# A change to a kernel

A Trainium2 kernel in raw Bass. Each change is traced through the code before it is run; then its result is given, and at the end why.

## The inputs

From the reference program:

~~~python
D_MODEL = 1024
BATCH = 1
SEQ = 256
DEPTH = 2
MOBA_HEAD_DIM = 128
MOBA_HEADS = D_MODEL // (2 * MOBA_HEAD_DIM)
MOBA_BLOCK = 256
MOBA_TOPK = 3
MOBA_QBLOCK = 32
GLA_DV = 128
GLA_HEADS = D_MODEL // (2 * GLA_DV)
GLA_DK = GLA_DV // 2
GLA_GATE_RANK = 16
GLA_GATE_NORM = 16.0
GLA_CHUNK = 64
GDN_DK = 128
GDN_DV = 128
GDN_HEADS = D_MODEL // GDN_DV
GDN_CONV = 4
GDN_CHUNK = 64
RPE_BUCKETS = 32
RPE_MAX_DIST = 2048
N_EXPERTS = 64
TOP_K = 6
N_GROUPS = 8
TOPK_GROUPS = 4
D_EXPERT = 256
D_SHARED = 256
ROUTED_SCALE = 2.5
MOE_BLOCK = 128
DEEPNORM_ALPHA = float((2 * DEPTH) ** 0.25)
DEEPNORM_BETA = float((8 * DEPTH) ** -0.25)
LN_EPS = 1e-5
NORM_EPS = 1e-6
N_EVEN = (DEPTH + 1) // 2
N_ODD = DEPTH // 2
MOBA_W = MOBA_HEADS * MOBA_HEAD_DIM
GLA_QK_W = GLA_HEADS * GLA_DK
GLA_V_W = GLA_HEADS * GLA_DV
EVEN_SPLITS = (MOBA_W, MOBA_W, MOBA_W, GLA_QK_W, GLA_QK_W, GLA_V_W, GLA_V_W, GLA_GATE_RANK)
EVEN_IN = sum(EVEN_SPLITS)
EVEN_MIX = MOBA_W + GLA_V_W
GRID_W = 64
def setup_inputs(seed=0):
    out = dict(first_inputs(seed))
    for name, value in second_inputs(seed + 1).items():
        if name != "x":
            out[name + "_2"] = value
    return out
def setup_inputs(seed=0):
    import zlib
    import numpy as np
    out = dict(_drawn_inputs(seed))
    spreads = {}
    factors = {'rpe_bias': 4.466,
     'ev_gk_w2': 4.68,
     'ev_gk_b': 8.0,
     'ev_norm': 8.0,
     'od_a_log': 3.877,
     'od_dt_bias': 3.18,
     'od_norm': 21.715,
     'ctx_2': 5.701,
     'b_mod_2': 5.454,
     'pool_scale_2': 5.573,
     'q_norm_g_2': 8.0,
     'k_norm_g_2': 8.0,
     'hy_conv_b_2': 8.0,
     'hy_b1_2': 8.0,
     'hy_b2_2': 5.433,
     'hy_freq_2': 8.0}
    for name, (base, spread) in spreads.items():
        noise = np.random.default_rng([zlib.crc32(name.encode()), seed]).standard_normal(out[name].shape)
        drawn = base * np.exp(spread * noise) if base else spread * noise
        out[name] = jnp.asarray(drawn.astype(out[name].dtype))
    for name, factor in factors.items():
        out[name] = (out[name] * factor).astype(out[name].dtype)
    return out
~~~

## The kernel

This version passes the check below. Parts that the changes do not touch are left out, as marked.

~~~python
import math
from contextlib import ExitStack
import numpy as np
import concourse.bass as bass
from concourse import mybir
F32 = mybir.dt.float32
ACT = mybir.ActivationFunctionType
ALU = mybir.AluOpType
AX = mybir.AxisListType
D = 1024
T = 256
NE = 64
ALPHA = float(4 ** 0.25)
STOP = None
CAP = 64
R0, R1 = 3, 1
def shape_constants():
    p = np.arange(128)
    blk = {}
    blk["ident"] = np.eye(128)
    blk["flip"] = np.eye(128)[::-1]
    blk["ones"] = np.ones((128, 128))
    same = (p[:, None] // 64) == (p[None, :] // 64)
    blk["incl"] = (same & (p[:, None] <= p[None, :])).astype(float)
    blk["after"] = (same & (p[:, None] > p[None, :])).astype(float)
    blk["same"] = same.astype(float)
    blk["before"] = (p[:, None] < p[None, :]).astype(float)
    blk["pick"] = (p[:, None] % 32 == np.arange(2)[None, :]).astype(float)
    blk["iota"] = np.broadcast_to(np.arange(64), (128, 64))
    lv = []
    for b in (1, 2, 4, 8, 16, 32):
        pair = (p[:, None] // (2 * b)) == (p[None, :] // (2 * b))
        lv.append(pair & (p[:, None] % (2 * b) >= b) & (p[None, :] % (2 * b) < b))
    blk["level"] = np.stack(lv, 1).reshape(128, -1).astype(float)
    rot = np.zeros((128, 128))
# ... lines 36 to 82 left out
    rs = np.ones((128, 512))
    rs[:, ::64] = 0.0
    blk["rset"] = rs
    eps = np.zeros((128, 4))
# ... lines 87 to 99 left out
class Queue:
    def __init__(self, sem):
        self.sem, self.n, self.ops, self.seen = sem, 0, [], {}
    def wait(self, *toks):
        for t in toks:
            if t is None:
                continue
            if isinstance(t, list):
                self.wait(*t)
                continue
            s, v = t
            if self.seen.get(s.name, 0) < v:
                self.seen[s.name] = v
                self.ops.append(lambda e, s=s, v=v: e.wait_ge(s, v))
    def do(self, fn, *toks, inc=True):
        self.wait(*toks)
        if not inc:
            self.ops.append(fn)
            return None
        self.n += 1
        self.ops.append(lambda e, s=self.sem: fn(e).then_inc(s, 1))
        return (self.sem, self.n)
    def last(self):
        return (self.sem, self.n)
    def enter(self, sem):
        self.kept = (self.sem, self.n, self.ops, dict(self.seen))
        self.sem, self.n, self.ops = sem, 0, []
    def leave(self, flag):
        body = self.ops
        self.sem, self.n, self.ops, self.seen = self.kept
        self.ops.append((flag, body))
    def emit(self, e):
        for n, op in enumerate(self.ops):
            if isinstance(op, tuple):
                flag, body = op
                reg = e.alloc_register(f"flag{n}_{self.sem.name}")
                e.reg_load(reg, flag)
                with e.If_ne(reg, 0):
                    for o in body:
                        o(e)
            else:
                op(e)
class Ring:
    def __init__(self, ids):
        self.ids, self.at = list(ids), 0
        self.free = {i: [] for i in ids}
    def take(self):
        i = self.ids[self.at % len(self.ids)]
        self.at += 1
        return i, self.free[i]
    def rel(self, i, *toks):
        self.free[i] = list(toks)
def build(nc, A, out, at, lo):
    ctx = ExitStack()
    with ctx:
        def sb(name, shape, dt=F32):
            return ctx.enter_context(nc.sbuf_tensor(name, shape, dt))
        def sem(name):
            return ctx.enter_context(nc.semaphore(name))
        pe, act, dve, pool, sp = (Queue(sem("s_" + n)) for n in ("pe", "act", "dve", "pool", "sp"))
        dcount = {}
        def dma(q, dst, src, s, *toks):
            dcount[s.name] = dcount.get(s.name, 0) + 16
            q.wait(*toks)
            q.ops.append(lambda e: e.dma_start(dst, src).then_inc(s, 16))
            return (s, dcount[s.name])
        NS = 6
# ... lines 167 to 171 left out
        xT = sb("xT", [128, 8, T])
        hT = sb("hT", [128, 8, T])
        slab = sb("slab", [128, 9, 2048])
        ps = [ctx.enter_context(nc.psum_tensor(f"ps{i}", [128, 512], F32)) for i in range(8)]
        pr = Ring(range(8))
        def C(name):
            c0, n = at[name]
            return cst[:, c0:c0 + n]
        ident, flip, ones = C("ident"), C("flip"), C("ones")
        eps5, eps6 = C("eps")[:, 0:1], C("eps")[:, 1:2]
        one_c = C("eps")[:, 2:3]
        def S(i, *dims):
            v = slab[:, i, :]
            if len(dims) == 1:
                return v[:, 0:dims[0]]
            if len(dims) == 2:
                return v[:, 0:dims[0] * dims[1]].rearrange("p (a b) -> p a b", b=dims[1])
            return v[:, 0:dims[0] * dims[1] * dims[2]].rearrange("p (a b c) -> p a b c", b=dims[1], c=dims[2])
        def bc(v, n):
            return v.unsqueeze(1).broadcast_to([v.shape[0], n, v.shape[1]])
        def inner(v, n):
            return v.unsqueeze(2).broadcast_to([v.shape[0], v.shape[1], n])
        def mm(o, lhsT, rhs, start, stop, *toks, inc=False, skip=False):
            return pe.do(lambda e: e.matmul(o, lhsT, rhs, start=start, stop=stop, skip_group_check=skip),
                         *toks, inc=inc)
        def tr(o, i, *toks, inc=False):
            n = i.shape[0]
            return pe.do(lambda e: e.transpose(o, i, ident[0:n, 0:n]), *toks, inc=inc)
        def afn(o, i, fn, *toks, scale=1.0, bias=0.0, acc=None):
            return act.do(lambda e: e.activation(o, i, fn, bias=bias, scale=scale, accum_out=acc), *toks)
        def tt(q, o, a, b, op, *toks):
            return q.do(lambda e: e.tensor_tensor(o, a, b, op), *toks)
        def ts(q, o, a, s1, s2, op0, op1, *toks):
            if s2 is None:
                return q.do(lambda e: e.tensor_scalar(o, a, s1, None, op0), *toks)
            return q.do(lambda e: e.tensor_scalar(o, a, s1, s2, op0, op1), *toks)
        def stt(o, a, s, b, op0, op1, *toks):
            return dve.do(lambda e: e.scalar_tensor_tensor(o, a, s, b, op0, op1), *toks)
        def copy(o, i, *toks):
            return dve.do(lambda e: e.tensor_copy(o, i), *toks)
        fill_rate = [0]
        def meet():
            all_ = [q.last() for q in (pe, act, dve, pool)]
            fill(fill_rate[0])
            for q in (pe, act, dve, pool):
                q.wait(*all_)
            return all_
        class Unit:
            pass
        def unit(src, a, b):
            u = Unit()
            u.i, free = wr.take()
            u.v = wplace(u.i)[:, 0:a * b].rearrange("p (a b) -> p a b", b=b)
            u.tok = dma(sp, u.v, src, (wsec[-1] if wsec else wsem)[u.i], *free)
            return u
        def wplace(i):
            return wbuf[:, i, :] if i < NS else (slab[:, 7, :], slab[:, 8, :],
                                                 wP[:, :, :].rearrange("p a b -> p (a b)"))[i - NS]
        def pair_unit(g, u_, k0):
            u = Unit()
            u.i, free = wr.take()
            u.v = wplace(u.i).rearrange("p (k n) -> p k n", n=512)
            for half, w in ((0, g), (1, u_)):
                u.tok = dma(sp, u.v[:, :, half * 256:half * 256 + 256],
                            w.rearrange("(p k) n -> p k n", k=8)[:, k0:k0 + 4, :], wsem[u.i], *free)
            return u
        def cols(w, c0, n):
            return unit(w.rearrange("(p k) n -> p k n", k=8)[:, :, c0:c0 + n], 8, n)
        def rows(w, k0):
            return unit(w.rearrange("(k p) n -> p k n", p=128)[:, k0:k0 + 2, :], 2, w.shape[1])
        def proj_f(w, c0, n, rhs, evac, *ready):
            u = cols(w, c0, n)
            b, free = pr.take()
            pe.wait(u.tok, free, *ready)
            for m in range((n + 127) // 128):
                mc = min(128, n - m * 128)
                for k in range(8):
                    t = mm(ps[b][0:mc, m * 256:(m + 1) * 256], u.v[:, k, m * 128:m * 128 + mc], rhs[:, k, :],
                           k == 0, k == 7, inc=(k == 7))
            wr.rel(u.i, t)
            pr.rel(b, evac(ps[b], t))
        def proj_t(w, c0, n, lhs, evac, *ready):
            u = cols(w, c0, n)
            b, free = pr.take()
            pe.wait(u.tok, free, *ready)
            for m in range(2):
                for k in range(8):
                    t = mm(ps[b][:, m * 256:m * 256 + n], lhs[:, k, m * 128:(m + 1) * 128], u.v[:, k, :],
                           k == 0, k == 7, inc=(k == 7))
            wr.rel(u.i, t)
            pr.rel(b, evac(ps[b], t))
        YB = (4, 5, 6, 7)
        def Y(j):
            return ps[YB[j // 2]][:, (j % 2) * 256:(j % 2) * 256 + 256]
        def down(u, rhs, first, last, *ready):
            pe.wait(u.tok, *ready)
            t = None
            for kk in range(2):
                for j in range(8):
                    fin = kk == 1 and j == 7
                    t = mm(Y(j), u.v[:, kk, j::8], rhs[kk], first and kk == 0 and j % 2 == 0,
                           last and kk == 1 and j % 2 == 1, inc=fin, skip=True)
            wr.rel(u.i, t)
            return t
        def take_y():
            toks = []
            for b in YB:
                toks += pr.free[b]
            pr.ids, pr.at = [0, 1, 2, 3], 0
            return toks
        def give_y(tok):
            for b in YB:
                pr.rel(b, tok)
            pr.ids, pr.at = list(range(8)), 0
# ... lines 286 to 297 left out
        vec = sb("vec", [128, 21, 8])
        small = {}
        def vload(i, src, n=1):
            if n == 1:
                return dma(pool, vec[:, i, :], src.rearrange("(p k) -> p k", k=8), s_sm)
            return dma(pool, vec[:, i:i + n, :], src.rearrange("s (p k) -> p s k", k=8), s_sm)
# ... lines 304 to 320 left out
        def srow(name, src):
            n = src.shape[0]
            place[name] = row[0]
            dma(pool, stage[row[0]:row[0] + n, 1, :], src, s_sm)
            row[0] += n
# ... lines 326 to 352 left out
        t_sm = dma(pool, adt[:, 1, :], A["od_dt_bias"].broadcast_to([128, 8]), s_sm)
        def vc(i, j):
            return vec[:, i, j:j + 1]
        def cv1(name, j=0):
            r = place[name] + j
            return colv[:, 1, r:r + 1]
        pe.wait(t_in, t_sm)
        b, free = pr.take()
        tr(ps[b][:, 0:96], stage[0:96, 0, :])
# ... lines 362 to 366 left out
        pr.rel(b, t_cols)
        def to_features(src, dst, tok):
            last = None
            for k2 in range(4):
                b, free = pr.take()
                pe.wait(free, tok)
                for kk in range(2):
                    for m in range(2):
# ... lines 375 to 385 left out
        mods = sb("mods", [128, 18, 8])
# ... lines 387 to 391 left out
        m_done = {}
        def half_section(w, s, half, base, ctx_too=False):
            def first():
                wv = w.rearrange("(p k) n -> p k n", k=8)
# ... lines 396 to 399 left out
                for q in range(2):
                    pe.wait(us[q].tok)
                    for i in range(4):
                        t = mm(ps[b][32 * i:32 * i + 32, :], cz[:, 0 if base < 12 else 1, 4 * q + i, :],
# ... lines 404 to 427 left out
        for l in range(2):
            for s_ in range(6):
                for hf in range(2):
                    tasks.append(half_section(A["ada_w"][l], s_, hf, 6 * l))
        for l in range(2):
            for s_ in range(3):
                for hf in range(2):
                    tasks.append(half_section(A["w_mod_2"][l], s_, hf, 12 + 3 * l, l == 0 and s_ < 2))
        t_left = [len(tasks)]
        def fill(n):
            for _ in range(n):
                if tasks:
                    f, g = tasks.pop(0)
                    later.append((g, f()))
                if len(later) > 1 or (later and not tasks):
                    g, x = later.pop(0)
                    g(*x)
        def fill_to(n):
            while len(tasks) > n:
                fill(1)
            while later:
                g, x = later.pop(0)
                g(*x)
            return dve.last()
        def mc(base, s, j):
            return mods[:, base + s, j:j + 1]
        def scale_shift(dst, src, g, bcol, *toks):
            for j in range(8):
                t = ts(dve, dst[:, j, :], src[:, j, :], g(j), bcol(j), ALU.mult, ALU.add, *toks)
            return t
        def col_sum(src, n, scale_tok, *toks):
            b, free = pr.take()
            pe.wait(free, *toks)
            for k in range(n):
                t = mm(ps[b][:, 0:256], ones, src[:, k, :], k == 0, k == n - 1, inc=(k == n - 1))
            return b, t
        rs_t = sb("rs_t", [128, 2, 512])
        eps_a = {1e-5: eps5, 1e-6: eps6}
        def rsqrt(o, tmp, src, scale, eps, *toks):
            t = afn(tmp, src, ACT.Ln, *toks, scale=scale, bias=eps_a[eps])
            return afn(o, tmp, ACT.Exp, t, scale=-0.5)
        def norm_to(dst, src, sq, eps, tok, mean=True):
            rs = rs_t[:, 0, 0:256]
            if mean:
                b, t = col_sum(src, 8, None, tok)
                t = ts(dve, rs_t[:, 1, 256:512], ps[b][:, 0:256], 1.0 / D, None, ALU.mult, None, t)
                pr.rel(b, t)
                tok = tt(dve, src, src, bc(rs_t[:, 1, 256:512], 8), ALU.subtract, t)
            t = afn(sq, src, ACT.Square, tok)
            b, t = col_sum(sq, 8, None, t)
            t = rsqrt(rs, rs_t[:, 1, 0:256], ps[b][:, 0:256], 1.0 / D, eps, t)
            pr.rel(b, t)
            return tt(dve, dst, src, bc(rs, 8), ALU.mult, t, tok)
        def residual(base, gsec, t_y, vi, l, hbase, hsec):
            u, sq = S(8, 8, 256), S(7, 8, 256)
            meet()
            t = ts(dve, u, xT[:, :, :], ALPHA, None, ALU.mult, None)
            for j in range(8):
                t = stt(u[:, j, :], Y(j), mc(base, gsec, j), u[:, j, :], ALU.mult, ALU.add, t_y, t)
            give_y(t)
            t = norm_to(u, u, sq, 1e-5, t)
            t = scale_shift(xT, u, lambda j: vc(vi + l, j), lambda j: vc(vi + 2 + l, j), t)
            if hbase is not None:
                t = scale_shift(hT, xT, lambda j: mc(hbase, hsec + 1, j), lambda j: mc(hbase, hsec, j), t)
            return t
        def out_proj(w, src, *ready):
            toks = take_y()
            for q in range(4):
                u = rows(w, 2 * q)
                t = down(u, [src[:, 2 * q, :], src[:, 2 * q + 1, :]], q == 0, q == 3, toks, *ready)
            return t
        rtS = sb("rtS", [128, 2, 66])
        rtG = sb("rtG", [128, 2, 12])
        rt8 = sb("rt8", [128, 2, 8, 8])
        rtm = S(6, 768).rearrange("p (a m e) -> p a m e", a=6, m=2)
        wT = rs_t[0:64, 0, 0:256]
        wov = rtm[:, 5, :, :]
        hid = S(0, 8, 256).rearrange("p (h m) n -> p h m n", m=2)
        hsg = S(1, 2, 256)
        flags = sb("flags", [1, 2], mybir.dt.int32)
        t_sent = pool.do(lambda e: e.memset(rtS[:, :, :], -2e38))
        t_sent = pool.do(lambda e: e.memset(rtG[:, :, :], -2e38), t_sent)
        def route(l, t_h):
            b, free = pr.take()
            u = cols(A["moe_router_w"][l], 0, 64)
            pe.wait(free, t_h, u.tok)
            for m in range(2):
                for k in range(8):
# ... lines 516 to 518 left out
            lg = ps[b][:, 0:128].rearrange("p (m e) -> p m e", m=2)
            sc, sel, gm, wk = rtm[:, 0, :, :], rtm[:, 1, :, :], rtm[:, 2, :, 0:8], rtm[:, 3, :, :]
            t = afn(sc, lg, ACT.Exp, t, scale=-1.0)
            pr.rel(b, t)
            t = ts(dve, sc, sc, 1.0, None, ALU.add, None, t)
            t = dve.do(lambda e: e.reciprocal(sc, sc), t)
            t = tt(dve, sel, sc, bc(rtb[:, l, :], 2), ALU.add, t)
            for m in range(2):
                for g in range(8):
# ... lines 528 to 584 left out
        def moe_rest(l):
# ... lines 586 to 610 left out
            for e in range(NE + 1):
                if e < NE:
# ... lines 613 to 621 left out
                    for m in range(2):
                        b, free = gu.take()
                        pe.wait(ug.tok, uu.tok, free)
                        for half, u in ((0, ug), (1, uu)):
                            for k in range(8):
# ... lines 627 to 649 left out
        def moe(l, t_h):
# ... lines 651 to 667 left out
            for m in range(2):
                b, free = pr.take()
                pe.wait(ug.tok, uu.tok, free)
                for half, u in ((0, ug), (1, uu)):
                    for k in range(8):
# ... lines 673 to 686 left out
            P = [pm[:, i, :].rearrange("p (m n) -> p m n", m=2) for i in range(2)]
            PW = [pm[:, 2 + i, :].rearrange("p (m n) -> p m n", m=2) for i in range(2)]
# ... lines 689 to 693 left out
            NG, NP = NE // 4, NE // 2
# ... lines 695 to 733 left out
            def scatter(q):
                pe.wait(t_S[q])
                for j in range(8):
                    t = mm(Y(j), ys[:, q % 2, j::8], tp[:, q % 2, 256:512], False, q == NP - 1 and j % 2 == 1,
                           inc=(j == 7), skip=True)
                return t
# ... lines 740 to 743 left out
            for q in range(NP):
# ... lines 745 to 755 left out
                for k in range(8):
                    k0 = k // 4 * 4
                    for i, e in enumerate(es):
                        u = us[(e, k0)]
                        if k == k0:
                            pe.wait(u.tok)
                        fin = k % 4 == 3
                        t = mm(ps[b][64 * i:64 * i + 64, :], xg[g % 2][:, k, o + 64 * i:o + 64 * i + 64],
# ... lines 764 to 784 left out
                for half in range(2):
                    b, free = pr.take()
                    pe.wait(free, t_t)
                    for kk in range(2):
                        for i in range(2):
                            pe.wait(ud[i].tok)
                            fin = kk == 1
                            t = mm(ps[b][64 * i:64 * i + 64, :],
# ... lines 793 to 804 left out
        scr = nc.dram_tensor("scr_tab", [4, 512], F32, kind="Internal")
        s_tab = sem("s_tab")
        stat = sb("stat", [128, 4, 16])
        def softmax_T(score_b, n, col, t_s, dst):
            pass
        def even_mixer(t_h):
# ... lines 811 to 819 left out
            P = S(5, 8, 256)
            PT = S(6, 8, 256)
            def to(dst, scale=1.0, a=True, n=512):
                def ev(p, t):
                    if a:
                        return afn(dst, p[:, 0:n], ACT.Copy, t, scale=scale)
                    return ts(dve, dst, p[:, 0:n], scale, None, ALU.mult, None, t)
                return ev
            def flat(v):
                return v.rearrange("p a b -> p (a b)")
            b, free = pr.take()
# ... lines 831 to 842 left out
            def to_t(dst, i):
                def ev(p, t):
                    return copy(dst[:, :, 256 * i:256 * i + 256], p[:, :].rearrange("p (m n) -> p m n", m=2), t)
                return ev
# ... lines 847 to 941 left out
            for c in range(4):
# ... lines 943 to 949 left out
                if c:
                    for h in (0, 2, 1, 3):
                        po, j = (h % 2) * 64, h // 2
                        t = mm(ps[b][:, h * 64:h * 64 + 64], st[po:po + 64, j, :],
                               qe[po:po + 64, j, c * 64:c * 64 + 64], False, True, t if h < 2 else None,
                               inc=(h >= 2), skip=True)
                t_o = afn(oT[:, :, c * 64:c * 64 + 64], ps[b][:, 0:256].rearrange("p (h i) -> p h i", h=4),
                          ACT.Copy, t)
                pr.rel(b, t_o)
                if c < 3:
# ... lines 960 to 966 left out
                    for j in range(2):
                        u = ps[b][:, j * 128:j * 128 + 128]
                        if c == 0:
                            t1 = copy(st[:, j, :], u, t)
                        else:
                            t1 = stt(st[:, j, :], st[:, j, :], dl[:, j * 4 + c:j * 4 + c + 1], u, ALU.mult,
                                     ALU.add, t)
                    pr.rel(b, t1)
            t = gated_norm(oT, gg, mix[:, 4:8, :], 4, cv1("evn"), t_o)
            meet()
            return out_proj(A["ev_w_out"][0], mix, t)
        def gated_norm(oT, gate, dst, n, wcol, tok):
            sq = S(8, 8, 256)
            t_s = afn(gate[:, 0:n, :], gate[:, 0:n, :], ACT.Silu, tok)
            t = afn(sq[:, 0:n, :], oT, ACT.Square, tok, t_s)
            for i in range(n // 2):
                b, free = pr.take()
                t1 = mm(ps[b][:, :], ones, sq[:, 2 * i:2 * i + 2, :], True, True, free, t, inc=True)
                r = sq[:, 2 * i:2 * i + 2, :].rearrange("p a b -> p (a b)")
                t2 = rsqrt(r, rs_t[:, i % 2, :], ps[b][:, :], 1.0 / 128, 1e-6, t1, dve.last())
                pr.rel(b, t2)
            t = stt(dst, oT, wcol, sq[:, 0:n, :], ALU.mult, ALU.mult, t2, t_cols)
            return tt(dve, dst, dst, gate[:, 0:n, :], ALU.mult, t, t_s)
        raw = misc[:, 0:3 * 518].rearrange("p (r m n) -> p r m n", r=3, m=2)
        gds = sb("gds", [128, 16, 16])
        t_raw = pool.do(lambda e: e.memset(raw[:, :, :, 0:3], 0.0))
        def delta_mixer(t_h):
            w = A["od_w_in"][0]
            qT, kT, vT, gate = S(0, 8, 256), S(1, 8, 256), S(2, 8, 256), S(3, 8, 256)
            rr = Ring(range(3))
            def flat(v):
                return v.rearrange("p a b -> p (a b)")
            ba = gds[:, 0:4, :].rearrange("p a b -> p (a b)")[:, 0:32].rearrange("p (m n) -> p m n", m=2)
            proj_t(w, 4096, 16, hT, lambda p, t: copy(ba, p[:, :].rearrange("p (m n) -> p m n", m=2)[:, :, 0:16], t),
                   t_h)
            be = gds[:, 4, :].rearrange("p (m n) -> p m n", m=2)
            gg = gds[:, 5, :].rearrange("p (m n) -> p m n", m=2)
            tz = gds[:, 6, :].rearrange("p (m n) -> p m n", m=2)
            ea = gds[:, 7, 0:8]
            t = afn(be, ba[:, :, 0:8], ACT.Exp, dve.last(), scale=-1.0)
            t = ts(dve, be, be, 1.0, None, ALU.add, None, t)
            t = dve.do(lambda e: e.reciprocal(be, be), t)
            t = tt(dve, gg, ba[:, :, 8:16], bc(adt[:, 1, :], 2), ALU.add, t)
            t = afn(tz, gg, ACT.Abs, t)
            t = afn(tz, tz, ACT.Exp, t, scale=-1.0)
            s1 = gds[:, 12, :].rearrange("p (m n) -> p m n", m=2)
            s2 = gds[:, 13, :].rearrange("p (m n) -> p m n", m=2)
            qq = gds[:, 14, :].rearrange("p (m n) -> p m n", m=2)
            t = ts(dve, s1, tz, 2.0, None, ALU.add, None, t)
            t = dve.do(lambda e: e.reciprocal(s1, s1), t)
            t = tt(dve, s1, s1, tz, ALU.mult, t)
            t = tt(dve, s2, s1, s1, ALU.mult, t)
            t = ts(dve, qq, s2, 1.0 / 15, None, ALU.mult, None, t)
            for n in (13, 11, 9, 7, 5, 3):
                t = stt(qq, qq, 1.0 / n, s2, ALU.add, ALU.mult, t)
            t = stt(qq, qq, 1.0, s1, ALU.add, ALU.mult, t)
            t = ts(dve, tz, qq, 2.0, None, ALU.mult, None, t)
# ... lines 1024 to 1040 left out
            DL = gds[:, 10:12, :].rearrange("p a b -> p (a b)")
# ... lines 1042 to 1044 left out
            t1 = afn(een, een, ACT.Exp, t1)
            t1 = afn(DL, ps[b][:, 32:64], ACT.Exp, t1)
            pr.rel(b, t1)
            def conv(dst, j0):
                def ev(p, t):
# ... lines 1050 to 1053 left out
                    for m in range(2):
# ... lines 1055 to 1058 left out
                        for k in range(1, 4):
                            t1 = stt(o, x[:, k:k + 256], colv[:, 0, k * 24 + j:k * 24 + j + 1], o, ALU.mult,
                                     ALU.add, t1)
                    rr.rel(r, t1)
                    afn(dst, dst, ACT.Silu, t1)
                    return tl
                return ev
            for s, dst in ((0, qT), (1, kT), (2, vT)):
                for i in range(4):
                    proj_f(w, s * 1024 + 256 * i, 256, hT, conv(dst[:, 2 * i:2 * i + 2, :], s * 8 + 2 * i), t_h)
            for i in range(4):
                g = gate[:, 2 * i:2 * i + 2, :]
                proj_f(w, 3072 + 256 * i, 256, hT,
                       lambda p, t, g=g: afn(g, p[:, :].rearrange("p (m n) -> p m n", m=2), ACT.Copy, t), t_h)
            meet()
            sq, rn = S(4, 8, 256), S(5, 8, 256)
            for x, scale in ((qT, 128 ** -0.5), (kT, 1.0)):
                t = afn(sq, x, ACT.Square, dve.last(), pe.last())
                for i in range(4):
                    b, free = pr.take()
                    t1 = mm(ps[b][:, :], ones, sq[:, 2 * i:2 * i + 2, :], True, True, free, t, inc=True)
                    t2 = rsqrt(flat(rn[:, 2 * i:2 * i + 2, :]), rs_t[:, i % 2, :], ps[b][:, :], 1.0, 1e-6, t1,
                               dve.last())
                    pr.rel(b, t2)
                t = stt(x, x, scale, rn, ALU.mult, ALU.mult, t2)
            meet()
            kg, ke, vt = S(4, 16, 128), S(5, 16, 128), S(6, 16, 128)
            for i in range(4):
                b, free = pr.take()
                pe.wait(free)
                for j in range(4):
                    h, m = 2 * i + j // 2, j % 2
                    t = tr(ps[b][:, j * 128:j * 128 + 128], kT[:, h, m * 128:m * 128 + 128], inc=(j == 3))
                t = afn(flat(ke[:, 4 * i:4 * i + 4, :]), ps[b][:, :], ACT.Copy, t)
                pr.rel(b, t)
                for j in range(4):
                    h, m = 2 * i + j // 2, j % 2
                    g = 4 * i + j
# ... lines 1097 to 1101 left out
                for j in range(4):
                    h, m = 2 * i + j // 2, j % 2
                    t = tr(ps[b][:, j * 128:j * 128 + 128], vT[:, h, m * 128:m * 128 + 128], inc=(j == 3))
                t = afn(flat(vt[:, 4 * i:4 * i + 4, :]), ps[b][:, :], ACT.Copy, t)
                pr.rel(b, t)
            meet()
            GM, DT = S(8, 4, 4, 128), S(2, 16, 128)
# ... lines 1109 to 1120 left out
            AT, QK = S(7, 16, 128), S(8, 16, 128)
# ... lines 1122 to 1156 left out
            for lv in range(6):
                M = C("level")[:, lv * 128:(lv + 1) * 128]
# ... lines 1159 to 1186 left out
            KC = S(7, 16, 128)
# ... lines 1188 to 1200 left out
            for c in range(4):
# ... lines 1202 to 1219 left out
                for h in range(8):
# ... lines 1221 to 1223 left out
                    if c:
                        t = mm(o, st[:, h, :], qT[:, h, c * 64:c * 64 + 64], False, True, inc=True)
                t_o = afn(oT[:, :, c * 64:c * 64 + 64], ps[b][:, :].rearrange("p (h i) -> p h i", h=8), ACT.Copy, t)
                pr.rel(b, t_o)
                if c < 3:
                    for i in range(2):
# ... lines 1230 to 1235 left out
                        for j in range(4):
                            h = 4 * i + j
                            u = ps[b][:, j * 128:j * 128 + 128]
                            if c == 0:
                                t1 = copy(st[:, h, :], u, t)
                            else:
                                t1 = stt(st[:, h, :], st[:, h, :], DL[:, c * 8 + h:c * 8 + h + 1], u, ALU.mult,
                                         ALU.add, t)
                        pr.rel(b, t1)
            mix = S(0, 8, 256)
            meet()
            t = gated_norm(oT, gate, mix, 8, cv1("odn"), t_o)
            meet()
            return out_proj(A["od_w_out"][0], mix, t)
        wP = sb("wP", [128, 16, 128])
        def rms_mod(src, base, gi, tok, dst, mcols=None):
            u, sq = S(8, 8, 256), S(7, 8, 256)
            t = afn(sq, src, ACT.Square, tok)
            b, t = col_sum(sq, 8, None, t)
            t = rsqrt(rs_t[:, 0, 0:256], rs_t[:, 1, 0:256], ps[b][:, 0:256], 1.0 / D, 1e-6, t)
            pr.rel(b, t)
            t = tt(dve, u, src, bc(rs_t[:, 0, 0:256], 8), ALU.mult, t, tok)
            for j in range(8):
                if mcols is None:
                    sc, sh = mc(base, 1, j), mc(base, 0, j)
                else:
                    sc, sh = mcols[:, 1, j:j + 1], mcols[:, 0, j:j + 1]
                t1 = ts(dve, u[:, j, :], u[:, j, :], vc(gi, j), sc, ALU.mult, ALU.mult, t, t_sm)
                t2 = ts(dve, dst[:, j, :], u[:, j, :], sh, None, ALU.add, None, t1)
            return t2
        s_cx = sem("s_cx")
        def attn_layer(t_x):
            w = A["ev_w_in_2"][0]
            free = meet()
            cin = S(6, 2, 1024)
            t = dma(pool, cin, A["ctx_2"][0].rearrange("(t p) n -> p t n", p=128), s_cx, *free)
            cT, hc = S(5, 8, 256), S(4, 8, 256)
            t = to_features(cin, cT, t)
            t_c = rms_mod(cT, 12, 8, t, hc, modc)
            meet()
            t_h = rms_mod(xT[:, :, :], 12, 8, t_x, hT)
            meet()
            def flat(v):
                return v.rearrange("p a b -> p (a b)")
            q = S(0, 8, 256)
# ... lines 1281 to 1284 left out
            def to(dst):
                return lambda p, t: afn(flat(dst), p[:, :], ACT.Copy, t)
            proj_f(w, 0, 256, hT, to(av), t_h)
            proj_f(w, 256, 256, hT, to(ag), t_h)
            for i in range(3):
                proj_f(w, 512 + 256 * i, 256, hT, to(q[:, 2 * i:2 * i + 2, :]), t_h)
            for c0, dst in ((1280, kk), (1536, None)):
                u = cols(w, c0, 256)
                for src, o in ((hc, 0), (hT, 1)):
                    b, free = pr.take()
                    pe.wait(u.tok, free, t_h, t_c)
                    for m in range(2):
                        for k in range(8):
                            a1 = u.v[:, k, m * 128:m * 128 + 128] if dst is not None else \
                                src[:, k, m * 128:m * 128 + 128]
                            a2 = src[:, k, :] if dst is not None else u.v[:, k, :]
                            t = mm(ps[b][:, m * 256:m * 256 + 256], a1, a2, k == 0, k == 7, inc=(k == 7))
                    if dst is not None:
                        t1 = copy(flat(kk[:, 2 * o:2 * o + 2, :]), ps[b][:, :], t)
                    else:
                        t1 = copy(flat(v[:, 2 * o:2 * o + 2, :]), ps[b][:, :], t)
                    pr.rel(b, t1)
                wr.rel(u.i, t)
            for i in range(3):
                proj_f(w, 1792 + 256 * i, 256, hT, to(bg[:, 2 * i:2 * i + 2, :]), t_h)
            meet()
            sq = S(7, 8, 256)
            rn = S(6, 8, 256)
            for x, n, nm in ((q, 6, "qn"), (kk, 4, "kn")):
                t = afn(sq[:, 0:n, :], x[:, 0:n, :], ACT.Square, dve.last(), pe.last())
                for i in range(n // 2):
                    b, free = pr.take()
                    t1 = mm(ps[b][:, :], ones, sq[:, 2 * i:2 * i + 2, :], True, True, free, t, inc=True)
                    t2 = rsqrt(flat(rn[:, 2 * i:2 * i + 2, :]), rs_t[:, i % 2, :], ps[b][:, :], 1.0 / 128, 1e-6,
                               t1, dve.last())
                    pr.rel(b, t2)
                t = stt(x[:, 0:n, :], x[:, 0:n, :], cv1(nm), rn[:, 0:n, :], ALU.mult, ALU.mult, t2)
            meet()
            for x, j in [(q, j) for j in range(6)] + [(kk, 2), (kk, 3)]:
                b, free = pr.take()
                t = mm(ps[b][:, 0:256], C("rot"), x[:, j, :], True, True, free, t_c2, inc=True)
                t = tt(dve, ps[b][:, 256:512], ps[b][:, 0:256], C("sinr"), ALU.mult, t)
                t1 = tt(dve, x[:, j, :], x[:, j, :], C("cosr"), ALU.mult, t)
                t = tt(dve, x[:, j, :], x[:, j, :], ps[b][:, 256:512], ALU.add, t1)
                pr.rel(b, t)
            t = None
            kr = wP[:, 0:8, :].rearrange("p a b -> p (a b)").rearrange("p (g n) -> p g n", g=2)
            for g in range(2):
                copy(kr[:, g, 0:256], kk[:, g, :], dve.last())
                t = copy(kr[:, g, 256:512], kk[:, 2 + g, :])
            mix = S(7, 8, 256)
            meet()
            P = S(4, 4, 512)
            PT = S(5, 2, 4, 256)
            scale = 128 ** -0.5
            for hp in range(3):
                for i in range(4):
# ... lines 1342 to 1345 left out
                    t = dve.do(lambda e, b=b, i=i: e.tensor_reduce(stat[:, 0, i:i + 1], ps[b][:, :], AX.X,
                                                                   ALU.max), t)
                    t = ts(dve, stat[:, 0, i:i + 1], stat[:, 0, i:i + 1], -scale, None, ALU.mult, None, t)
                    t = afn(P[:, i, :], ps[b][:, :], ACT.Exp, t, pe.last(), bias=stat[:, 0, i:i + 1], scale=scale,
                            acc=stat[:, 1, i:i + 1])
                    pr.rel(b, t)
                    t = dve.do(lambda e, i=i: e.reciprocal(stat[:, 2, i:i + 1], stat[:, 1, i:i + 1]), t)
                    tp = ts(dve, P[:, i, :], P[:, i, :], stat[:, 2, i:i + 1], None, ALU.mult, None, t)
                for i in range(2):
# ... lines 1355 to 1411 left out
        nrm = sb("nrm", [128, 2, 12])
        def sin_layer(dst, src, bi, tok):
            x, k = hd[:, 4, :], hd[:, 5, :]
            fr = colv[0:64, 2, 2:3]
# ... lines 1416 to 1426 left out
        def hyena_layer(t_x):
# ... lines 1428 to 1434 left out
            meet()
            def flat(v):
                return v.rearrange("p a b -> p (a b)")
            b, free = pr.take()
# ... lines 1439 to 1490 left out
            KR = [S(4, 1536), S(5, 1536)]
            KI = [S(6, 1536), S(7, 1536)]
            DC = C("dc").rearrange("p (a b) -> p a b", a=2)
            DS = C("ds").rearrange("p (a b) -> p a b", a=2)
# ... lines 1495 to 1538 left out
            CT = C("dct").rearrange("p (a b) -> p a b", a=2)
            ST = C("dst").rearrange("p (a b) -> p a b", a=2)
            zt = wP[:, 0:12, :].rearrange("p a b -> p (a b)").rearrange("p (m n) -> p m n", m=2)
            ZR, ZI = S(8, 2048)[:, 0:768], S(8, 2048)[:, 768:1536]
            tmp = kc_x[:, :, :].rearrange("p a b -> p (a b)")[:, 0:768]
            YR = [hT[:, :, :].rearrange("p a b -> p (a b)")[:, 0:768],
                  hT[:, :, :].rearrange("p a b -> p (a b)")[:, 768:1536]]
            YI = [yib[:, 0, :], yib[:, 1, :]]
# ... lines 1547 to 1588 left out
            FC = C("fc").rearrange("p (a b) -> p a b", a=2)
            FS = C("fs").rearrange("p (a b) -> p a b", a=2)
            PQ = S(1, 8, 256)
# ... lines 1592 to 1602 left out
            for j in range(2):
# ... lines 1604 to 1606 left out
                for q, mat in ((0, FC), (1, FS)):
                    for m in range(2):
                        t = mm(ps[b][:, 0:256], PQ[:, 2 * q + m, j * 128:j * 128 + 128], mat[:, m, :], n == 0,
                               n == 3, inc=(n == 3))
                        n += 1
                t = afn(yt[:, j, :], ps[b][:, 0:256], ACT.Copy, t, scale=1.0 / 256)
                pr.rel(b, t)
            u = unit(A["fn_w_2"][0].rearrange("(k p) n -> p k n", p=128), 2, 256)
            for j in range(2):
                b, free = pr.take()
                pe.wait(free, u.tok, act.last())
                for c in range(2):
                    t = mm(ps[b][:, 0:256], u.v[:, c, j * 128:j * 128 + 128], yt[:, c, :], c == 0, c == 1,
                           inc=(c == 1))
                t1 = tt(dve, z[:, 6 + j, :], ps[b][:, 0:256], gt[:, 6 + j, :], ALU.mult, t)
                pr.rel(b, t1)
            wr.rel(u.i, t)
            t = tt(dve, z[:, 0:6, :], z[:, 0:6, :], gt[:, 0:6, :], ALU.mult, t1)
            meet()
            t_y = out_proj(A["od_w_out_2"][0], z, t)
            for j in range(8):
                t = stt(xT[:, j, :], Y(j), mc(15, 2, j), xT[:, j, :], ALU.mult, ALU.add, t_y)
            give_y(t)
            return t
        yib = misc[:, 0:1536].rearrange("p (a n) -> p a n", a=2)
        def whole():
            t_m = fill_to(36 - 4)
            t_h = scale_shift(hT, xT, lambda j: mc(0, 1, j), lambda j: mc(0, 0, j), t_m, t_x)
            if STOP == "h0":
                return t_h
            fill_rate[0] = R0
            t_y = even_mixer(t_h)
            fill_rate[0] = 0
            t_h = residual(0, 2, t_y, 0, 0, 0, 3)
            if STOP == "x1":
                return t_h
            t_y = moe(0, t_h)
            fill_to(12)
            t_h = residual(0, 5, t_y, 4, 0, 6, 0)
            if STOP == "x2":
                return t_h
            fill_rate[0] = R1
            t_y = delta_mixer(t_h)
            fill_rate[0] = 0
            t_h = residual(6, 2, t_y, 0, 1, 6, 3)
            if STOP == "x3":
                return t_h
            t_y = moe(1, t_h)
            t_xx = residual(6, 5, t_y, 4, 1, None, 0)
            if STOP == "x4":
                return t_xx
            fill_to(0)
            t_xx = attn_layer(t_xx)
            if STOP == "x5":
                return t_xx
            return hyena_layer(t_xx)
        t_end = whole()
        meet()
        u, sq = S(8, 8, 256), S(7, 8, 256)
        if STOP is None:
            t = afn(sq, xT[:, :, :], ACT.Square, t_end)
            b, t = col_sum(sq, 8, None, t)
            t = rsqrt(rs_t[:, 0, 0:256], rs_t[:, 1, 0:256], ps[b][:, 0:256], 1.0 / D, 1e-6, t)
            pr.rel(b, t)
            t = tt(dve, u, xT[:, :, :], bc(rs_t[:, 0, 0:256], 8), ALU.mult, t)
            for j in range(8):
                t1 = ts(dve, u[:, j, :], u[:, j, :], vc(10, j), None, ALU.mult, None, t, t_sm)
            t = t1
        else:
            t = copy(u, xT[:, :, :], t_end)
        xo = S(6, 2, 1024)
        for m in range(2):
            for k2 in range(2):
                b, free = pr.take()
                pe.wait(free, t)
                for kk in range(4):
                    tp = tr(ps[b][:, kk * 128:kk * 128 + 128], u[:, 4 * k2 + kk, m * 128:m * 128 + 128],
                            inc=(kk == 3))
                o = xo[:, m, :].rearrange("p (f k) -> p k f", k=8)[:, 4 * k2:4 * k2 + 4, :]
                t1 = copy(o, ps[b][:, :].rearrange("p (k f) -> p k f", k=4), tp)
                pr.rel(b, t1)
        s_out = sem("s_out")
        t = dma(sp, out[0].rearrange("(t p) n -> p t n", p=128), xo, s_out, t1)
        sp.wait(t)
        block = ctx.enter_context(nc.Block())
        @block.sync
        def _(e):
            sp.emit(e)
        @block.gpsimd
        def _(e):
            pool.emit(e)
        @block.scalar
        def _(e):
            act.emit(e)
        @block.vector
        def _(e):
            dve.emit(e)
        @block.tensor
        def _(e):
            pe.emit(e)
def kernel(**inputs):
# ... lines 1708 to 1714 left out
    for name, a in list(inputs.items()) + [("consts", consts)]:
        a = _np.ascontiguousarray(a)
        arrays[f"in_{name}"] = a
        args[name] = nc.dram_tensor(f"in_{name}", a.shape, _mybir.dt.from_np(a.dtype), kind="ExternalInput").ap()
    o = nc.dram_tensor("out_0", (1, 256, 1024), _mybir.dt.float32, kind="ExternalOutput").ap()
# ... lines 1720 to 1723 left out
~~~

## The check

Each version is built for the chip and then run in the instruction-level simulator with its race detector on. The run must end, and the outputs must be finite and agree with the reference within bounds. A version can fail by a data race, a semaphore race, a deadlock, NaN or inf, wrong values, a read of memory that it has not written, or a refusal by the build. The simulator fills memory that was never written with NaN and refuses most reads of bytes that still belong to an earlier tile.

## Change 1, to the kernel above

~~~diff
--- before.py
+++ after.py
@@ -13,7 +13,7 @@
 ALPHA = float(4 ** 0.25)
 STOP = None
 CAP = 64
-R0, R1 = 3, 1
+R0, R1 = 3, 2
 def shape_constants():
     p = np.arange(128)
     blk = {}
@@ -462,34 +462,59 @@
                 t = mm(ps[b][:, 0:256], ones, src[:, k, :], k == 0, k == n - 1, inc=(k == n - 1))
             return b, t
         rs_t = sb("rs_t", [128, 2, 512])
-        eps_a = {1e-5: eps5, 1e-6: eps6}
+        comb = sb("comb", [128, 4, 8])
+        rs_free = [[], []]
         def rsqrt(o, tmp, src, scale, eps, *toks):
-            t = afn(tmp, src, ACT.Ln, *toks, scale=scale, bias=eps_a[eps])
-            return afn(o, tmp, ACT.Exp, t, scale=-0.5)
-        def norm_to(dst, src, sq, eps, tok, mean=True):
-            rs = rs_t[:, 0, 0:256]
-            if mean:
-                b, t = col_sum(src, 8, None, tok)
-                t = ts(dve, rs_t[:, 1, 256:512], ps[b][:, 0:256], 1.0 / D, None, ALU.mult, None, t)
-                pr.rel(b, t)
-                tok = tt(dve, src, src, bc(rs_t[:, 1, 256:512], 8), ALU.subtract, t)
-            t = afn(sq, src, ACT.Square, tok)
-            b, t = col_sum(sq, 8, None, t)
-            t = rsqrt(rs, rs_t[:, 1, 0:256], ps[b][:, 0:256], 1.0 / D, eps, t)
+            t = ts(dve, tmp, src, scale, eps, ALU.mult, ALU.add, *toks)
+            t = dve.do(lambda e: e.reciprocal(tmp, tmp), t)
+            return afn(o, tmp, ACT.Sqrt, t)
+        def rsqrt2(o, i, src, scale, eps, *toks):
+            t = rsqrt(o, rs_t[:, i % 2, :], src, scale, eps, *toks, *rs_free[i % 2])
+            rs_free[i % 2] = [t]
+            return t
+        def rstd(src, sq, eps, tok):
+            b, free = pr.take()
+            pe.wait(free)
+            for i in range(4):
+                t = afn(sq[:, 2 * i:2 * i + 2, :], src[:, 2 * i:2 * i + 2, :], ACT.Square, tok[i])
+                pe.wait(t)
+                for k in (2 * i, 2 * i + 1):
+                    t = mm(ps[b][:, 0:256], ones, sq[:, k, :], k == 0, k == 7, inc=(k == 7))
+            t = rsqrt(rs_t[:, 0, 0:256], rs_t[:, 1, 0:256], ps[b][:, 0:256], 1.0 / D, eps, t)
             pr.rel(b, t)
-            return tt(dve, dst, src, bc(rs, 8), ALU.mult, t, tok)
-        def residual(base, gsec, t_y, vi, l, hbase, hsec):
+            return t
+        def residual(base, gsec, t_y, vi, l, hbase, hsec, alpha=True):
             u, sq = S(8, 8, 256), S(7, 8, 256)
             meet()
-            t = ts(dve, u, xT[:, :, :], ALPHA, None, ALU.mult, None)
+            g0, b0, g1, b1 = (comb[:, i, :] for i in range(4))
+            f = ALPHA if alpha else 1.0
+            ts(dve, g0, vec[:, vi + l, :], f, None, ALU.mult, None, dve.last())
+            ts(dve, b0, vec[:, vi + 2 + l, :], f, None, ALU.mult, None)
+            if hbase is not None:
+                tt(dve, g1, vec[:, vi + l, :], mods[:, hbase + hsec + 1, :], ALU.mult)
+                t = tt(dve, b1, vec[:, vi + 2 + l, :], mods[:, hbase + hsec + 1, :], ALU.mult)
+                tt(dve, b1, b1, mods[:, hbase + hsec, :], ALU.add, t)
+            b, free = pr.take()
+            pe.wait(free)
             for j in range(8):
-                t = stt(u[:, j, :], Y(j), mc(base, gsec, j), u[:, j, :], ALU.mult, ALU.add, t_y, t)
+                t = stt(u[:, j, :], Y(j), mc(base, gsec, j), xT[:, j, :], ALU.mult, ALU.add, t_y)
+                t1 = mm(ps[b][:, 0:256], ones, u[:, j, :], j == 0, j == 7, t, inc=(j == 7))
             give_y(t)
-            t = norm_to(u, u, sq, 1e-5, t)
-            t = scale_shift(xT, u, lambda j: vc(vi + l, j), lambda j: vc(vi + 2 + l, j), t)
-            if hbase is not None:
-                t = scale_shift(hT, xT, lambda j: mc(hbase, hsec + 1, j), lambda j: mc(hbase, hsec, j), t)
-            return t
+            toks = []
+            for i in range(4):
+                o = u[:, 2 * i:2 * i + 2, :]
+                toks.append(stt(o, bc(ps[b][:, 0:256], 2), -1.0 / D, o, ALU.mult, ALU.add, t1))
+            pr.rel(b, toks[-1])
+            r = rs_t[:, 0, 0:256]
+            t = rstd(u, sq, 1e-5, toks)
+            for i in range(4):
+                o = u[:, 2 * i:2 * i + 2, :]
+                t1 = tt(dve, o, o, bc(r, 2), ALU.mult, t)
+                for j in (2 * i, 2 * i + 1):
+                    t2 = afn(xT[:, j, :], u[:, j, :], ACT.Identity, t1, scale=g0[:, j:j + 1], bias=b0[:, j:j + 1])
+                    if hbase is not None:
+                        t2 = ts(dve, hT[:, j, :], u[:, j, :], g1[:, j:j + 1], b1[:, j:j + 1], ALU.mult, ALU.add, t1)
+            return t2
         def out_proj(w, src, *ready):
             toks = take_y()
             for q in range(4):
@@ -983,7 +1008,7 @@
                 b, free = pr.take()
                 t1 = mm(ps[b][:, :], ones, sq[:, 2 * i:2 * i + 2, :], True, True, free, t, inc=True)
                 r = sq[:, 2 * i:2 * i + 2, :].rearrange("p a b -> p (a b)")
-                t2 = rsqrt(r, rs_t[:, i % 2, :], ps[b][:, :], 1.0 / 128, 1e-6, t1, dve.last())
+                t2 = rsqrt2(r, i, ps[b][:, :], 1.0 / 128, 1e-6, t1)
                 pr.rel(b, t2)
             t = stt(dst, oT, wcol, sq[:, 0:n, :], ALU.mult, ALU.mult, t2, t_cols)
             return tt(dve, dst, dst, gate[:, 0:n, :], ALU.mult, t, t_s)
@@ -1077,8 +1102,7 @@
                 for i in range(4):
                     b, free = pr.take()
                     t1 = mm(ps[b][:, :], ones, sq[:, 2 * i:2 * i + 2, :], True, True, free, t, inc=True)
-                    t2 = rsqrt(flat(rn[:, 2 * i:2 * i + 2, :]), rs_t[:, i % 2, :], ps[b][:, :], 1.0, 1e-6, t1,
-                               dve.last())
+                    t2 = rsqrt2(flat(rn[:, 2 * i:2 * i + 2, :]), i, ps[b][:, :], 1.0, 1e-6, t1)
                     pr.rel(b, t2)
                 t = stt(x, x, scale, rn, ALU.mult, ALU.mult, t2)
             meet()
@@ -1250,18 +1274,15 @@
         wP = sb("wP", [128, 16, 128])
         def rms_mod(src, base, gi, tok, dst, mcols=None):
             u, sq = S(8, 8, 256), S(7, 8, 256)
-            t = afn(sq, src, ACT.Square, tok)
-            b, t = col_sum(sq, 8, None, t)
-            t = rsqrt(rs_t[:, 0, 0:256], rs_t[:, 1, 0:256], ps[b][:, 0:256], 1.0 / D, 1e-6, t)
-            pr.rel(b, t)
-            t = tt(dve, u, src, bc(rs_t[:, 0, 0:256], 8), ALU.mult, t, tok)
-            for j in range(8):
-                if mcols is None:
-                    sc, sh = mc(base, 1, j), mc(base, 0, j)
-                else:
-                    sc, sh = mcols[:, 1, j:j + 1], mcols[:, 0, j:j + 1]
-                t1 = ts(dve, u[:, j, :], u[:, j, :], vc(gi, j), sc, ALU.mult, ALU.mult, t, t_sm)
-                t2 = ts(dve, dst[:, j, :], u[:, j, :], sh, None, ALU.add, None, t1)
+            g1 = comb[:, 0, :]
+            sc, sh = (mods[:, base + 1, :], mods[:, base, :]) if mcols is None else (mcols[:, 1, :], mcols[:, 0, :])
+            t_c = tt(dve, g1, vec[:, gi, :], sc, ALU.mult, dve.last(), t_sm)
+            t = rstd(src, sq, 1e-6, [tok] * 4)
+            for i in range(4):
+                o = u[:, 2 * i:2 * i + 2, :]
+                t1 = tt(dve, o, src[:, 2 * i:2 * i + 2, :], bc(rs_t[:, 0, 0:256], 2), ALU.mult, t, tok)
+                for j in (2 * i, 2 * i + 1):
+                    t2 = ts(dve, dst[:, j, :], u[:, j, :], g1[:, j:j + 1], sh[:, j:j + 1], ALU.mult, ALU.add, t1, t_c)
             return t2
         s_cx = sem("s_cx")
         def attn_layer(t_x):
@@ -1315,8 +1336,8 @@
                 for i in range(n // 2):
                     b, free = pr.take()
                     t1 = mm(ps[b][:, :], ones, sq[:, 2 * i:2 * i + 2, :], True, True, free, t, inc=True)
-                    t2 = rsqrt(flat(rn[:, 2 * i:2 * i + 2, :]), rs_t[:, i % 2, :], ps[b][:, :], 1.0 / 128, 1e-6,
-                               t1, dve.last())
+                    t2 = rsqrt2(flat(rn[:, 2 * i:2 * i + 2, :]), i, ps[b][:, :], 1.0 / 128, 1e-6,
+                               t1)
                     pr.rel(b, t2)
                 t = stt(x[:, 0:n, :], x[:, 0:n, :], cv1(nm), rn[:, 0:n, :], ALU.mult, ALU.mult, t2)
             meet()
@@ -1632,6 +1653,7 @@
         def whole():
             t_m = fill_to(36 - 4)
             t_h = scale_shift(hT, xT, lambda j: mc(0, 1, j), lambda j: mc(0, 0, j), t_m, t_x)
+            t_x0 = ts(dve, xT[:, :, :], xT[:, :, :], ALPHA, None, ALU.mult, None, t_h)
             if STOP == "h0":
                 return t_h
             fill_rate[0] = R0
@@ -1641,7 +1663,7 @@
             if STOP == "x1":
                 return t_h
             t_y = moe(0, t_h)
-            fill_to(12)
+            fill_to(14)
             t_h = residual(0, 5, t_y, 4, 0, 6, 0)
             if STOP == "x2":
                 return t_h
@@ -1652,7 +1674,7 @@
             if STOP == "x3":
                 return t_h
             t_y = moe(1, t_h)
-            t_xx = residual(6, 5, t_y, 4, 1, None, 0)
+            t_xx = residual(6, 5, t_y, 4, 1, None, 0, False)
             if STOP == "x4":
                 return t_xx
             fill_to(0)
@@ -1664,16 +1686,15 @@
         meet()
         u, sq = S(8, 8, 256), S(7, 8, 256)
         if STOP is None:
-            t = afn(sq, xT[:, :, :], ACT.Square, t_end)
-            b, t = col_sum(sq, 8, None, t)
-            t = rsqrt(rs_t[:, 0, 0:256], rs_t[:, 1, 0:256], ps[b][:, 0:256], 1.0 / D, 1e-6, t)
-            pr.rel(b, t)
-            t = tt(dve, u, xT[:, :, :], bc(rs_t[:, 0, 0:256], 8), ALU.mult, t)
-            for j in range(8):
-                t1 = ts(dve, u[:, j, :], u[:, j, :], vc(10, j), None, ALU.mult, None, t, t_sm)
-            t = t1
+            t = rstd(xT, sq, 1e-6, [t_end] * 4)
+            for i in range(4):
+                o = u[:, 2 * i:2 * i + 2, :]
+                t1 = tt(dve, o, xT[:, 2 * i:2 * i + 2, :], bc(rs_t[:, 0, 0:256], 2), ALU.mult, t)
+                for j in (2 * i, 2 * i + 1):
+                    t2 = ts(dve, u[:, j, :], u[:, j, :], vc(10, j), None, ALU.mult, None, t1, t_sm)
+            t = t2
         else:
-            t = copy(u, xT[:, :, :], t_end)
+            t = ts(dve, u, xT[:, :, :], 1 / ALPHA if STOP in ('x1', 'x2', 'x3') else 1.0, None, ALU.mult, None, t_end)
         xo = S(6, 2, 1024)
         for m in range(2):
             for k2 in range(2):
~~~

### Trace

Step 1. The hunks in order.
- `R1` goes from 1 to 2: the background tasks issued per `meet()` in `delta_mixer`.
- `comb` [128,4,8] and `rs_free` are new. `rsqrt` becomes DVE scale-add, DVE reciprocal, ACT Sqrt. `rsqrt2`, `rstd` are new; `norm_to`, `eps_a` go.
- `residual` is rewritten: slabs 7 and 8, `comb`, Y banks 4 to 7, one bank from 0 to 3, `xT` now written by ACT.
- `gated_norm`, `delta_mixer`, `attn_layer`: `rsqrt2` replaces `rsqrt(..., dve.last())`.
- `rms_mod` uses `comb[:, 0, :]` and `rstd`.
- `whole`: `xT` pre-scaled by ALPHA, `fill_to(14)`, last residual with `alpha=False`.
- Tail: `rstd` and paired multiplies; the debugging branch undoes the scale.

Step 2. Tasks. There are 24 ada half-sections and 12 of `w_mod_2`, 36 in all. `fill_to(32)` finishes sections 0 and 1. `fill_to(14)` finishes 22 tasks, so layer-1 sections 0 to 4 (mods 6 to 10) exist and `later` is empty. The next `residual(0,5,...,6,0)` reads mods 5, 6, 7. `residual(6,2,...,6,3)` reads 8, 9, 10. Of the ada sections only mods 11 is outstanding, first read in `residual(6,5,...)`. Does `delta_mixer` finish it? Its printed code has six `meet()` calls; at rate 2 the first issues both halves and evacuates one, the second evacuates the other. The bodies `first` and `second` are partly left out, but R0 = 3 already issues several tasks per meeting. Mods 11 is ready.

Step 3. `rsqrt`: `t = ts(dve, tmp, src, scale, eps, ...)` reads one PSUM operand and takes two immediates, legal on VectorE. Reciprocal waits for that token, and Sqrt waits for the reciprocal. `pr.rel(b, t2)` releases the bank on Sqrt, later than the DVE read. The value is sqrt(1/(s*x+eps)), equal to exp(-0.5 ln(...)).

Step 4. `rs_t` is now written by DVE and read by ACT: can trip i = 2 overwrite row 0 before Sqrt of trip 0 has read it? `*rs_free[i % 2]` holds that Sqrt token, and the DVE write waits for it. Trips 0 and 1 use different rows. In attention, q has trips 0, 1, 2 and kk has 0, 1; kk trip 0 waits for q trip 2. Other users of `rs_t` (`rstd` and `wT` among them) are separated from these by a `meet()`.

Step 5. `dve.last()` was dropped from those calls. Could kk's Sqrt overwrite `rn` while q's `stt` reads it? The square at the head of each x keeps `dve.last(), pe.last()`, so ACT waits for that `stt` first. In `gated_norm` Sqrt overwrites `sq`, which PE read: the DVE op waits for `t1`, and Sqrt waits for DVE. Both are ordered through real waits.

Step 6. `residual`, first part. After `meet()`, `comb` has no pending reader. `g0`, `b0`, `g1`, `b1` read `vec` and `mods`; the vec DMA is covered through PE's wait on `t_sm`, `t_cols` and the `gated_norm` wait on it. `b1` is updated in place, waiting for its producer. ALPHA goes into `g0` and `b0` only; `g1 = g*m` and `b1 = b*m + shift` stay unscaled, so hT is the old formula. xT carries ALPHA from `t_x0` onward, and the last residual has f = 1. The values agree.

Step 7. `pr.take()` comes before `give_y`, so b is in 0 to 3 and Y is in 4 to 7. For j = 0, DVE reads bank 4 while later PE writes bank b: no shared bank. Each mm waits for its own `stt` token; the last has inc. start is j == 0, stop j == 7, one group. `give_y(t)` carries the last `stt`. Mean: `stt(o, bc(ps[b][:, 0:256], 2), -1.0 / D, o, ...)` has shapes [128,2,256], one PSUM input, and waits for `t1`, which follows every PE read of u. `pr.rel(b, toks[-1])` precedes the take in `rstd`, so even the same bank is safe.

Step 8. `rstd`: trip i = 0 squares columns 0 and 1 after `toks[0]`; PE waits for ACT and runs k = 0, 1. Trip 3 runs k = 6, 7 with inc on 7. Sqrt follows every square on ACT, so DVE's in-place `tt(dve, o, o, bc(r, 2), ...)`, waiting for Sqrt, follows ACT's reads of u. The fp32 operands and broadcasts are legal.

Step 9. ACT writes `xT[:, j, :]` with `scale=g0[:, j:j+1], bias=b0[:, j:j+1]`, per-partition pointers, which the Trainium skill allows for ACTIVATE. It waits for `t1`, later on DVE than the `stt` that read xT and the writes of `comb`.

Step 10. With hbase set, `t2` returned is the last DVE write of hT. ACT may still be reading u (slab 8) and writing xT. Who touches them next? xT is read by the next `residual` after `meet()`, or in attention after `meet()`. With hbase None, `t2` is the last ACT token. Slab 8 is the doubt: previously t_h implied every u read was finished, now it does not. `delta_mixer` first writes S(8) in `GM`, after several meetings. In `moe`, `wplace` can place a weight unit in `slab[:, 8, :]`, and the handover lines of `moe` are left out. Anything freed by a `meet()` result includes `act.last()`; a handover on t_h alone would race. The printed lines show no such handover, so this stays an open risk, not a finding.

Step 11. `rms_mod`: both calls in `attn_layer` follow a `meet()`, so `comb`, slab 7, slab 8 and `rs_t` are free. `t_c` waits for `dve.last()` and `t_sm`; the final `ts` waits for `t1` and `t_c`. `modc` rows are taken whole; its declaration is left out, but the old code indexed columns 0 to 7 of it. gamma*scale is folded before multiplying by the normalized value, an equal product.

Step 12. Tail: `rstd(xT, ...)` slices xT directly, squares after `t_end`, and the last DVE token `t2` covers all eight columns for PE's `pe.wait(free, t)`. `comb` costs 128 bytes per partition; the total cannot be formed. A call to `norm_to` or `eps_a` in left-out lines cannot be excluded; every printed caller was converted.

Step 13. No certain fault was met. The riskiest new access is ACT's read of slab 8 and write of xT past the returned token; for printed consumers it is closed by `for q in (pe, act, dve, pool): q.wait(*all_)` in `meet()`. If it fails, a data race over slab 8 in `moe` is the likeliest form. The forecast is a pass.

Verdict before the run: it passes the check (chance of passing: 75 in 100).

### Result

The version passed the check.

## Why change 1 passed

A near version failed with a data race:

~~~text
RaceCondition: Single-core race (core 0)
WRITE(rs_t) without proper synchronization with prior op READ(rs_t) which is Activation instruction #223, but this WRITE is only synchronized with Activation instructions through #222.
Prior Instruction I-3073 : ACT Activation wait:S[s_dve]>=722 out=[dt.float32@slab_set+10240:[[18432, 128], [1, 512]]] in=[dt.float32@rs_t_set:[[1024, 128], [1, 512]], 0, 1, 0] func=ActivationFunctionType.Sqrt  update:S[s_act]++1
[cut]
~~~

From that version to this one:

~~~diff
--- before.py
+++ after.py
@@ -464,8 +464,13 @@
         rs_t = sb("rs_t", [128, 2, 512])
         comb = sb("comb", [128, 4, 8])
+        rs_free = [[], []]
         def rsqrt(o, tmp, src, scale, eps, *toks):
             t = ts(dve, tmp, src, scale, eps, ALU.mult, ALU.add, *toks)
             t = dve.do(lambda e: e.reciprocal(tmp, tmp), t)
             return afn(o, tmp, ACT.Sqrt, t)
+        def rsqrt2(o, i, src, scale, eps, *toks):
+            t = rsqrt(o, rs_t[:, i % 2, :], src, scale, eps, *toks, *rs_free[i % 2])
+            rs_free[i % 2] = [t]
+            return t
         def rstd(src, sq, eps, tok):
             b, free = pr.take()
@@ -1004,5 +1009,5 @@
                 t1 = mm(ps[b][:, :], ones, sq[:, 2 * i:2 * i + 2, :], True, True, free, t, inc=True)
                 r = sq[:, 2 * i:2 * i + 2, :].rearrange("p a b -> p (a b)")
-                t2 = rsqrt(r, rs_t[:, i % 2, :], ps[b][:, :], 1.0 / 128, 1e-6, t1, dve.last())
+                t2 = rsqrt2(r, i, ps[b][:, :], 1.0 / 128, 1e-6, t1)
                 pr.rel(b, t2)
             t = stt(dst, oT, wcol, sq[:, 0:n, :], ALU.mult, ALU.mult, t2, t_cols)
@@ -1098,6 +1103,5 @@
                     b, free = pr.take()
                     t1 = mm(ps[b][:, :], ones, sq[:, 2 * i:2 * i + 2, :], True, True, free, t, inc=True)
-                    t2 = rsqrt(flat(rn[:, 2 * i:2 * i + 2, :]), rs_t[:, i % 2, :], ps[b][:, :], 1.0, 1e-6, t1,
-                               dve.last())
+                    t2 = rsqrt2(flat(rn[:, 2 * i:2 * i + 2, :]), i, ps[b][:, :], 1.0, 1e-6, t1)
                     pr.rel(b, t2)
                 t = stt(x, x, scale, rn, ALU.mult, ALU.mult, t2)
@@ -1333,6 +1337,6 @@
                     b, free = pr.take()
                     t1 = mm(ps[b][:, :], ones, sq[:, 2 * i:2 * i + 2, :], True, True, free, t, inc=True)
-                    t2 = rsqrt(flat(rn[:, 2 * i:2 * i + 2, :]), rs_t[:, i % 2, :], ps[b][:, :], 1.0 / 128, 1e-6,
-                               t1, dve.last())
+                    t2 = rsqrt2(flat(rn[:, 2 * i:2 * i + 2, :]), i, ps[b][:, :], 1.0 / 128, 1e-6,
+                               t1)
                     pr.rel(b, t2)
                 t = stt(x[:, 0:n, :], x[:, 0:n, :], cv1(nm), rn[:, 0:n, :], ALU.mult, ALU.mult, t2)
~~~

The easiest place to break is the reuse of `rs_t`. In the kernel before the change, `rsqrt` ran `ACT.Ln` and then `ACT.Exp`, so one engine both wrote and read `tmp`. Now DVE writes `tmp` (`ts`, then `reciprocal`) and ACT reads it in Sqrt. In `delta_mixer` the four trips alternate rows through `i % 2`, so trip 2 rewrites the row that trip 0's Sqrt reads.

The near version gave that DVE write only `t1, dve.last()`. `dve.last()` does not cover a later ACT read. `t1` comes from a matmul that waited for the Square, not for any Sqrt. The message fits: the reader is a Sqrt writing 512 elements at slab offset 10240 = 5 × 2048, the start of `rn = S(5, 8, 256)`, so trip 0. The write is synchronized only through #222, likely the Square. The message does not print the writing instruction; it is likely trip 2's `ts`, since trip 1 uses the other row.

`rsqrt2` prevents this with `*toks, *rs_free[i % 2]` and `rs_free[i % 2] = [t]`: the next write of a row waits for that row's last Sqrt. The deciding rule, that a write needs a wait covering the earlier read on another engine, comes from the message. The effect on a chip is not run.

The trace in hindsight. The forecast was right. Step 4 decided it: it asked whether trip 2 could overwrite row 0 and closed it with `*rs_free[i % 2]`, the line the near version lacked.

Step 2 is false in "its printed code has six `meet()` calls": five are printed. Its result stands, since the first two meetings at rate 2 already finish mods 11. Step 1's "the debugging branch undoes the scale" is too wide: the tail divides by `ALPHA` for `x1`, `x2` and `x3` but not for `h0`, although `t_x0` has scaled `xT` by then; `STOP = None` leaves that branch out of this run.

Step 4's separation of `wT` by a `meet()` rested on left-out lines, and so did step 2's task bodies. Step 10's open doubt over slab 8 in `moe`, and step 12's over leftover callers of `norm_to`, are settled for this build and simulator run only.

To carry over. When a scratch row's writer moves to a different engine from its reader, check that each rewrite of the row waits for the previous reader's token or for one that covers it; the writer's own last token and a matmul token taken before that read do not cover it.
